# Differential-attention score matmuls: query layout in SBUF and the contraction rows used for the two maps of each head

A Trainium2 kernel in Tile, reviewed for correctness before it was run.

## The reference

~~~python
import math
import jax, jax.numpy as jnp
from jax import lax
import numpy as np
D_MODEL = 1024
BATCH = 1
SEQ = 256
DEPTH = 1
MEM_LEN = 256
DA_HEADS = 8
DA_HEAD_DIM = 64
DA_QK = DA_HEADS * 2 * DA_HEAD_DIM
DA_V = DA_HEADS * 2 * DA_HEAD_DIM
Q_BLOCK = 128
SSD_EXPAND = 2
SSD_INNER = SSD_EXPAND * D_MODEL
SSD_HEAD_DIM = 64
SSD_HEADS = SSD_INNER // SSD_HEAD_DIM
SSD_GROUPS = 4
SSD_HEADS_PER_GROUP = SSD_HEADS // SSD_GROUPS
SSD_STATE = 128
SSD_CONV = 4
SSD_CHUNK = 128
SSD_CONV_DIM = SSD_INNER + 2 * SSD_GROUPS * SSD_STATE
XA_HEADS = 4
XA_HEAD_DIM = D_MODEL // XA_HEADS
D_FF = 2816
N_BRANCH = 2
IN_SIZES = (DA_QK, DA_QK, DA_V, SSD_INNER, SSD_CONV_DIM, SSD_HEADS, N_BRANCH * D_MODEL)
IN_WIDTH = DA_QK + DA_QK + DA_V + SSD_INNER + SSD_CONV_DIM + SSD_HEADS + N_BRANCH * D_MODEL
NORM_EPS = 1e-6
SUBLN_EPS = 1e-5
kernel_name = "hybrid_diffattn_ssd_gated_macaron"
def _rmsnorm(x, g, eps=NORM_EPS):
    xf = x.astype(jnp.float32)
    y = xf * lax.rsqrt(jnp.mean(xf * xf, axis=-1, keepdims=True) + eps)
    return (y * g.astype(jnp.float32)).astype(x.dtype)
def _swiglu(h, w_gu, w_down):
    g, u = jnp.split(h @ w_gu, 2, axis=-1)
    return (jax.nn.silu(g) * u) @ w_down
def _diff_attention(q, k, v, lam):
    b, s = q.shape[0], q.shape[1]
    q1, q2 = q[:, :, :, 0].transpose(0, 2, 1, 3), q[:, :, :, 1].transpose(0, 2, 1, 3)
    k1, k2 = k[:, :, :, 0].transpose(0, 2, 1, 3), k[:, :, :, 1].transpose(0, 2, 1, 3)
    vh = v.transpose(0, 2, 1, 3)
    nblk = s // Q_BLOCK
    scale = DA_HEAD_DIM ** -0.5
    key_pos = jnp.arange(s)
    def blocks(t):
        return t.reshape(b, DA_HEADS, nblk, Q_BLOCK, DA_HEAD_DIM).transpose(2, 0, 1, 3, 4)
    def one_block(args):
        q1b, q2b, start = args
        mask = (start + jnp.arange(Q_BLOCK))[:, None] >= key_pos[None, :]
        def probs(qb, kk):
            sc = jnp.einsum('bhqd,bhkd->bhqk', qb, kk).astype(jnp.float32) * scale
            return jax.nn.softmax(jnp.where(mask, sc, -jnp.inf), axis=-1)
        p = probs(q1b, k1) - lam * probs(q2b, k2)
        return jnp.einsum('bhqk,bhke->bhqe', p.astype(vh.dtype), vh)
    out = lax.map(one_block, (blocks(q1), blocks(q2), jnp.arange(nblk, dtype=jnp.int32) * Q_BLOCK))
    return out.transpose(1, 2, 0, 3, 4).reshape(b, DA_HEADS, s, 2 * DA_HEAD_DIM)
def _segsum(a):
    t = a.shape[-1]
    cs = jnp.cumsum(a, axis=-1)
    seg = cs[..., :, None] - cs[..., None, :]
    return jnp.where(jnp.tril(jnp.ones((t, t), dtype=bool)), seg, -jnp.inf)
def _ssd_chunked(xdt, adt, bm, cm):
    b, s = xdt.shape[0], xdt.shape[1]
    c = s // SSD_CHUNK
    G, R, P, N, Lc = SSD_GROUPS, SSD_HEADS_PER_GROUP, SSD_HEAD_DIM, SSD_STATE, SSD_CHUNK
    X = xdt.astype(jnp.float32).reshape(b, c, Lc, G, R, P)
    A = adt.astype(jnp.float32).reshape(b, c, Lc, G, R).transpose(0, 3, 4, 1, 2)
    Bc = bm.astype(jnp.float32).reshape(b, c, Lc, G, N)
    Cc = cm.astype(jnp.float32).reshape(b, c, Lc, G, N)
    a_cs = jnp.cumsum(A, axis=-1)
    Lmat = jnp.exp(_segsum(A))
    cb = jnp.einsum('bclgn,bcsgn->bgcls', Cc, Bc)
    y_diag = jnp.einsum('bgrcls,bcsgrp->bclgrp', cb[:, :, None] * Lmat, X)
    decay_states = jnp.exp(a_cs[..., -1:] - a_cs)
    states = jnp.einsum('bclgn,bgrcl,bclgrp->bcgrpn', Bc, decay_states, X)
    chunk_end = jnp.pad(a_cs[..., -1], ((0, 0), (0, 0), (0, 0), (1, 0)))
    decay_chunk = jnp.exp(_segsum(chunk_end))
    states = jnp.concatenate([jnp.zeros_like(states[:, :1]), states], axis=1)
    prev_states = jnp.einsum('bgrzc,bcgrpn->bzgrpn', decay_chunk, states)[:, :-1]
    y_off = jnp.einsum('bclgn,bcgrpn,bgrcl->bclgrp', Cc, prev_states, jnp.exp(a_cs))
    return (y_diag + y_off).reshape(b, s, SSD_HEADS, P)
def _depthwise_causal_conv(u, w, bias):
    y = lax.conv_general_dilated(u, w.astype(u.dtype)[:, None, :], window_strides=(1,),
                                 padding=[(SSD_CONV - 1, 0)],
                                 dimension_numbers=('NWC', 'WIO', 'NWC'),
                                 feature_group_count=u.shape[-1])
    return y + bias.astype(u.dtype)
def _layer(x, mem, layer_idx,
           ffn1_pre_g, ffn1_post_g, ffn1_w_gu, ffn1_w_down,
           mix_pre_g, mix_post_g, w_in, b_gate,
           da_lambda_q1, da_lambda_k1, da_lambda_q2, da_lambda_k2, da_subln_g,
           ssd_conv_w, ssd_conv_b, ssd_dt_bias, ssd_A_log, ssd_D, ssd_norm_g,
           w_branch_attn, w_branch_ssd, w_mix_out,
           xa_pre_g, xa_post_g, mem_norm_g, xa_w_q, xa_w_kv, xa_w_o,
           ffn2_pre_g, ffn2_post_g, ffn2_w_gu, ffn2_w_down):
    b, s, _ = x.shape
    x = x + 0.5 * _rmsnorm(_swiglu(_rmsnorm(x, ffn1_pre_g), ffn1_w_gu, ffn1_w_down), ffn1_post_g)
    h = _rmsnorm(x, mix_pre_g)
    cuts = [sum(IN_SIZES[:i + 1]) for i in range(len(IN_SIZES) - 1)]
    q, k, v, z, xbc, dt_raw, gate_logits = jnp.split(h @ w_in, cuts, axis=-1)
    lam_init = 0.8 - 0.6 * math.exp(-0.3 * layer_idx)
    lam = (jnp.exp(jnp.sum(da_lambda_q1 * da_lambda_k1).astype(jnp.float32))
           - jnp.exp(jnp.sum(da_lambda_q2 * da_lambda_k2).astype(jnp.float32)) + lam_init)
    o = _diff_attention(q.reshape(b, s, DA_HEADS, 2, DA_HEAD_DIM),
                        k.reshape(b, s, DA_HEADS, 2, DA_HEAD_DIM),
                        v.reshape(b, s, DA_HEADS, 2 * DA_HEAD_DIM), lam)
    o = _rmsnorm(o, da_subln_g, SUBLN_EPS) * (1.0 - lam_init)
    attn_out = o.transpose(0, 2, 1, 3).reshape(b, s, DA_V) @ w_branch_attn
    xbc = jax.nn.silu(_depthwise_causal_conv(xbc, ssd_conv_w, ssd_conv_b))
    xs, bm, cm = jnp.split(xbc, [SSD_INNER, SSD_INNER + SSD_GROUPS * SSD_STATE], axis=-1)
    dt = jax.nn.softplus(dt_raw.astype(jnp.float32) + ssd_dt_bias.astype(jnp.float32))
    a = -jnp.exp(ssd_A_log.astype(jnp.float32))
    xh = xs.reshape(b, s, SSD_HEADS, SSD_HEAD_DIM)
    y = _ssd_chunked(xh * dt[..., None], a * dt,
                     bm.reshape(b, s, SSD_GROUPS, SSD_STATE), cm.reshape(b, s, SSD_GROUPS, SSD_STATE))
    y = (y + ssd_D.astype(jnp.float32)[:, None] * xh).astype(x.dtype).reshape(b, s, SSD_INNER)
    yg = (y * jax.nn.silu(z)).reshape(b, s, SSD_GROUPS, SSD_INNER // SSD_GROUPS)
    y = _rmsnorm(yg, ssd_norm_g.reshape(SSD_GROUPS, SSD_INNER // SSD_GROUPS), SUBLN_EPS)
    ssd_out = y.reshape(b, s, SSD_INNER) @ w_branch_ssd
    g_attn, g_ssd = jnp.split(jax.nn.sigmoid(gate_logits + b_gate), N_BRANCH, axis=-1)
    mixed = (g_attn * attn_out + g_ssd * ssd_out) @ w_mix_out
    x = x + _rmsnorm(mixed, mix_post_g)
    hq = _rmsnorm(x, xa_pre_g)
    qx = (hq @ xa_w_q).reshape(b, s, XA_HEADS, XA_HEAD_DIM)
    kx, vx = jnp.split(_rmsnorm(mem, mem_norm_g) @ xa_w_kv, 2, axis=-1)
    m = mem.shape[1]
    kx = kx.reshape(b, m, XA_HEADS, XA_HEAD_DIM)
    vx = vx.reshape(b, m, XA_HEADS, XA_HEAD_DIM)
    sc = jnp.einsum('bqhd,bkhd->bhqk', qx, kx).astype(jnp.float32) * (XA_HEAD_DIM ** -0.5)
    p = jax.nn.softmax(sc, axis=-1).astype(vx.dtype)
    xo = jnp.einsum('bhqk,bkhd->bqhd', p, vx).reshape(b, s, D_MODEL) @ xa_w_o
    x = x + _rmsnorm(xo, xa_post_g)
    x = x + 0.5 * _rmsnorm(_swiglu(_rmsnorm(x, ffn2_pre_g), ffn2_w_gu, ffn2_w_down), ffn2_post_g)
    return x
def setup_inputs(seed: int = 0) -> dict:
    key = jax.random.key(seed)
    ks = iter(jax.random.split(key, 48))
    L = DEPTH
    def nrm(shape, scale):
        return scale * jax.random.normal(next(ks), shape, jnp.float32)
    def gain(n):
        return 1.0 + 0.02 * jax.random.normal(next(ks), (L, n), jnp.float32)
    inp = {}
    inp["x"] = nrm((BATCH, SEQ, D_MODEL), 1.0)
    inp["mem"] = nrm((BATCH, MEM_LEN, D_MODEL), 1.0)
    inp["ffn1_pre_g"] = gain(D_MODEL)
    inp["ffn1_post_g"] = gain(D_MODEL)
    inp["ffn1_w_gu"] = nrm((L, D_MODEL, 2 * D_FF), D_MODEL ** -0.5)
    inp["ffn1_w_down"] = nrm((L, D_FF, D_MODEL), D_FF ** -0.5)
    inp["mix_pre_g"] = gain(D_MODEL)
    inp["mix_post_g"] = gain(D_MODEL)
    inp["w_in"] = nrm((L, D_MODEL, IN_WIDTH), D_MODEL ** -0.5)
    inp["b_gate"] = nrm((L, N_BRANCH * D_MODEL), 0.02)
    inp["da_lambda_q1"] = nrm((L, DA_HEAD_DIM), 0.1)
    inp["da_lambda_k1"] = nrm((L, DA_HEAD_DIM), 0.1)
    inp["da_lambda_q2"] = nrm((L, DA_HEAD_DIM), 0.1)
    inp["da_lambda_k2"] = nrm((L, DA_HEAD_DIM), 0.1)
    inp["da_subln_g"] = gain(2 * DA_HEAD_DIM)
    inp["ssd_conv_w"] = nrm((L, SSD_CONV, SSD_CONV_DIM), SSD_CONV ** -0.5)
    inp["ssd_conv_b"] = nrm((L, SSD_CONV_DIM), 0.02)
    u = jax.random.uniform(next(ks), (L, SSD_HEADS), jnp.float32)
    dt0 = jnp.exp(u * (math.log(0.1) - math.log(0.001)) + math.log(0.001))
    inp["ssd_dt_bias"] = dt0 + jnp.log(-jnp.expm1(-dt0))
    inp["ssd_A_log"] = jnp.log(jax.random.uniform(next(ks), (L, SSD_HEADS), jnp.float32, 1.0, 16.0))
    inp["ssd_D"] = 1.0 + nrm((L, SSD_HEADS), 0.1)
    inp["ssd_norm_g"] = gain(SSD_INNER)
    inp["w_branch_attn"] = nrm((L, DA_V, D_MODEL), DA_V ** -0.5)
    inp["w_branch_ssd"] = nrm((L, SSD_INNER, D_MODEL), SSD_INNER ** -0.5)
    inp["w_mix_out"] = nrm((L, D_MODEL, D_MODEL), D_MODEL ** -0.5)
    inp["xa_pre_g"] = gain(D_MODEL)
    inp["xa_post_g"] = gain(D_MODEL)
    inp["mem_norm_g"] = gain(D_MODEL)
    inp["xa_w_q"] = nrm((L, D_MODEL, D_MODEL), D_MODEL ** -0.5)
    inp["xa_w_kv"] = nrm((L, D_MODEL, 2 * D_MODEL), D_MODEL ** -0.5)
    inp["xa_w_o"] = nrm((L, D_MODEL, D_MODEL), D_MODEL ** -0.5)
    inp["ffn2_pre_g"] = gain(D_MODEL)
    inp["ffn2_post_g"] = gain(D_MODEL)
    inp["ffn2_w_gu"] = nrm((L, D_MODEL, 2 * D_FF), D_MODEL ** -0.5)
    inp["ffn2_w_down"] = nrm((L, D_FF, D_MODEL), D_FF ** -0.5)
    return inp
def reference(x, mem, ffn1_pre_g, ffn1_post_g, ffn1_w_gu, ffn1_w_down,
              mix_pre_g, mix_post_g, w_in, b_gate,
              da_lambda_q1, da_lambda_k1, da_lambda_q2, da_lambda_k2, da_subln_g,
              ssd_conv_w, ssd_conv_b, ssd_dt_bias, ssd_A_log, ssd_D, ssd_norm_g,
              w_branch_attn, w_branch_ssd, w_mix_out,
              xa_pre_g, xa_post_g, mem_norm_g, xa_w_q, xa_w_kv, xa_w_o,
              ffn2_pre_g, ffn2_post_g, ffn2_w_gu, ffn2_w_down):
    for l in range(DEPTH):
        x = _layer(x, mem, l,
                   ffn1_pre_g[l], ffn1_post_g[l], ffn1_w_gu[l], ffn1_w_down[l],
                   mix_pre_g[l], mix_post_g[l], w_in[l], b_gate[l],
                   da_lambda_q1[l], da_lambda_k1[l], da_lambda_q2[l], da_lambda_k2[l], da_subln_g[l],
                   ssd_conv_w[l], ssd_conv_b[l], ssd_dt_bias[l], ssd_A_log[l], ssd_D[l], ssd_norm_g[l],
                   w_branch_attn[l], w_branch_ssd[l], w_mix_out[l],
                   xa_pre_g[l], xa_post_g[l], mem_norm_g[l], xa_w_q[l], xa_w_kv[l], xa_w_o[l],
                   ffn2_pre_g[l], ffn2_post_g[l], ffn2_w_gu[l], ffn2_w_down[l])
    return x
_drawn_inputs = setup_inputs
def setup_inputs(seed=0):
    import zlib
    import numpy as np
    out = dict(_drawn_inputs(seed))
    spreads = {}
    factors = {'ffn1_pre_g': 3.081,
     'ffn1_post_g': 4.763,
     'mix_post_g': 4.142,
     'b_gate': 8.0,
     'da_lambda_q1': 8.0,
     'da_subln_g': 6.591,
     'ssd_conv_b': 4.048,
     'ssd_norm_g': 5.494,
     'xa_pre_g': 4.985,
     'xa_post_g': 17.28,
     'mem_norm_g': 3.305,
     'ffn2_pre_g': 28.063,
     'ffn2_post_g': 46.596}
    for name, (base, spread) in spreads.items():
        noise = np.random.default_rng([zlib.crc32(name.encode()), seed]).standard_normal(out[name].shape)
        drawn = base * np.exp(spread * noise) if base else spread * noise
        out[name] = __import__('jax').numpy.asarray(drawn.astype(out[name].dtype))
    for name, factor in factors.items():
        out[name] = (out[name] * factor).astype(out[name].dtype)
    return out
~~~

## The kernel before

This version passed the check below.

Parts that the change does not touch are left out, as marked.

~~~python
from contextlib import ExitStack, contextmanager, nullcontext
import concourse.bass as bass
import concourse.tile as tile
from concourse import mybir
from concourse._compat import with_exitstack
from concourse.masks import make_identity
F32 = mybir.dt.float32
F32R = mybir.dt.float32r
BF16 = mybir.dt.bfloat16
I32 = mybir.dt.int32
AF = mybir.ActivationFunctionType
ALU = mybir.AluOpType
AX = mybir.AxisListType
PSUM = bass.MemoryType.PSUM
DRAM = bass.MemoryType.DRAM
P = 128
S = 256
NT = S // P
D = 1024
KD = D // P
D_FF = 2816
FG = 256
NEG = -3.0e38
NORM_EPS = 1e-6
SUB_EPS = 1e-5
LAM_INIT = 0.2
DA_HEADS = 8
SSD_HEADS = 32
HG = 8
HP = 64
C_Q, C_K, C_V, C_Z, C_X, C_B, C_C, C_DT = 0, 1024, 2048, 3072, 5120, 7168, 7680, 8192
GCH = 416
NSLOT = 9
NRAW = 6
CHP = 100
# ... lines 36 to 53 left out
def tile_hybrid_layer(ctx: ExitStack, tc: tile.TileContext, a: dict, out: bass.AP):
    nc = tc.nc
    V, A, T, G, SY = Engine(tc, nc.vector), Engine(tc, nc.scalar), nc.tensor, nc.gpsimd, nc.sync
    cp = ctx.enter_context(tc.tile_pool(name="const", bufs=1))
    sp = ctx.enter_context(tc.tile_pool(name="small", bufs=3))
    wp = ctx.enter_context(tc.tile_pool(name="wts", bufs=8))
    hp_ = ctx.enter_context(tc.tile_pool(name="hT", bufs=1))
    ps = ctx.enter_context(tc.tile_pool(name="ps", bufs=4, space=PSUM))
    dp = ctx.enter_context(tc.tile_pool(name="dram", bufs=1, space=DRAM))
    def mm_bank(name):
        return ps.tile([P, 512], F32, tag="mm", bufs=2, name=name)
    def ch_bank(name):
        return ps.tile([P, 512], F32, tag="ch", bufs=2, name=name)
    def acc_bank(name):
        return ps.tile([P, 512], F32, tag="acc", bufs=4, name=name)
    def pool(name, bufs=1):
        return tc.tile_pool(name=name, bufs=bufs, reuse_waits="tile")
# ... lines 71 to 78 left out
    def start(key, gen):
        chains[key] = gen
        active.append(key)
        step(key)
    def finish(key):
# ... lines 84 to 89 left out
    x_sb = cp.tile([P, NT, D], F32, name="x_sb")
    for c in range(2):
        SY.dma_start(out=x_sb[:, 0, c * 512:(c + 1) * 512], in_=a["x"][0, :P, c * 512:(c + 1) * 512])
    ident = cp.tile([P, P], F32, name="ident")
    make_identity(nc, ident)
    junk = cp.tile([P, 512], BF16, name="junk")
    def issue_after(after, i):
        return nullcontext() if after is None else tc.issue_after(after[i].ins)
    def wslot(z, name, xtra=None):
        pl, bufs = (wp, NSLOT) if xtra is None else xtra
        return pl.tile([P, 1024], F32R, tag=f"w{z}", bufs=bufs, name=f"w{z}_{name}")
    def wraw(name):
        return wp.tile([P, 1024], F32, tag="raw", bufs=NRAW, name=f"raw_{name}")
# ... lines 103 to 112 left out
    class Weights:
        def __init__(self, parts, nk, width, name, after=None, loaded=(), xtra=None):
            self.kp = 1024 // width
            self.w = []
            n = self.kp * width
            for i in range(nk // self.kp):
                raw = loaded[i] if i < len(loaded) else load(parts, i, self.kp, name)
                hi, lo = (wslot(z, name, xtra[i] if isinstance(xtra, list) else xtra) for z in ("hi", "lo"))
                aft = after[i] if isinstance(after, list) else after
                with issue_after(aft, 0):
                    ah = A.copy(hi[:, :n], raw[:, :n])
                with issue_after(aft, 1):
                    vl = V.tensor_tensor(out=lo[:, :n], in0=raw[:, :n], in1=hi[:, :n].bitcast(F32), op=ALU.subtract)
                self.split = ah, vl
                self.w.append([z[:, :n].rearrange("p (k f) -> p k f", k=self.kp) for z in (hi, lo)])
        def __call__(self, k, f0, f1):
            hi, lo = self.w[k // self.kp]
# ... lines 130 to 134 left out
    RS = (-0.6773502389723005, 0.9603120500050846, -3.180982385939104, 2.9610977020738423)
    RS_MAGIC = float(0x5F1A533F)
    def rstd_of(ss, n, eps, w, name, scale=1.0, ss2=None, part=1.0):
        a, b, c, d = RS
        f = 1.0 / (n * scale * scale * part)
        v = sp.tile([P, w], F32, tag="rs_v", name=f"rsv_{name}")
# ... lines 141 to 145 left out
        y = sp.tile([P, w], F32, tag="rs_y", name=f"rsy_{name}")
        V.tensor_scalar(out=y.bitcast(I32), in0=v.bitcast(I32), scalar1=-0.5, scalar2=RS_MAGIC,
                        op0=ALU.mult, op1=ALU.add)
        q = sp.tile([P, w], F32, tag="rs_q", name=f"rsq_{name}")
# ... lines 150 to 154 left out
        e = sp.tile([P, w], F32, tag="rs_e", name=f"rse_{name}")
        l = sp.tile([P, w], F32, tag="rs_l", name=f"rsl_{name}")
# ... lines 157 to 161 left out
    def split_evac(bank, hi, lo, scale=1.0):
        if scale == 1.0:
            return (A.copy(hi, bank),
                    V.tensor_tensor(out=lo, in0=bank, in1=hi.bitcast(F32), op=ALU.subtract))
        return (A.activation(hi, bank, AF.Copy, scale=scale),
                V.scalar_tensor_tensor(out=lo, in0=bank, scalar=scale, in1=hi.bitcast(F32),
                                       op0=ALU.mult, op1=ALU.subtract))
    def transpose_split(src, hi, lo, t, nk, name, scale=1.0):
        for j in range(nk // 4):
            b = ch_bank(f"tp_{name}{t}{j}")
            for i in range(4):
# ... lines 173 to 179 left out
    def hT_tiles(name):
        return parts(hp_.tile([P, KD, 2, S], F32R, tag="hT", name=f"hT_{name}"))
    HALF = (slice(0, 512), slice(512, 1024))
    def gain(nrm, ap, name):
        g = nrm.tile([P, D], F32, tag="gain", bufs=2, name=f"g_{name}")
        SY.dma_start(out=g, in_=ap.partition_broadcast(P))
        return g
    def norm_tile(nrm, xt, g, t, name, xn=None, early=True):
        s2 = sp.tile([P, 2], F32, tag="ss", name=f"ss_{name}{t}")
        if xn is None:
            xn = nrm.tile([P, D], F32, tag="xn", bufs=2, name=f"xn_{name}{t}")
# ... lines 191 to 202 left out
        return xn, (sq, last)
    def norm_T_tile(nrm, xt, g, hT, t, name, early=True):
        xn, last = norm_tile(nrm, xt, g, t, name, early=early)
        return last, transpose_split(xn, hT[0], hT[1], t, KD, name)
    def post_norm(nrm, acc, g, t, half, name):
        s2 = sp.tile([P, 2], F32, tag="ss", name=f"pss_{name}{t}")
        y = nrm.tile([P, D], F32, tag="xn", bufs=2, name=f"py_{name}{t}")
# ... lines 210 to 223 left out
    def proj_A2(w, hT, f, bank):
# ... lines 225 to 228 left out
        tick()
    def proj_B(w, hT, t, ks, width, bank, k0=0, first=True, last=True):
        for k in ks:
            mm3(bank, hT[0][:, k, t * P:(t + 1) * P], hT[1][:, k, t * P:(t + 1) * P], *w(k - k0, 0, width),
# ... lines 233 to 243 left out
    NG = D_FF // FG
    HOLD = 4
    FIRST = 2
# ... lines 247 to 249 left out
    def ffn(fp, hT, post_g, w_gu, w_down, name, ws, second, nrm, midway=None):
        def hidden(g):
            return [fp.tile([P, 2, S], F32R, name=f"h{z}_{name}{g}", tag=f"h{z}", bufs=HOLD + 1) for z in "hl"]
        def gate_up(g):
            gw, uw = gu_w(w_gu, g, name, (evac, evac) if g < FIRST + 2 else (None, None))
            def both(w, z, bank_of):
                o = fp.tile([P, 2, S], F32, name=f"{z}_{name}{g}", tag=z, bufs=2)
                for f in range(2):
                    b = bank_of(f"{z}{f}_{name}{g}")
                    proj_A2(w, hT, f, b)
                    small = fp.tile([P, S], F32, name=f"{z}s{f}_{name}{g}", tag="small", bufs=3)
                    A.copy(small, b[:, S:])
                    V.tensor_tensor(out=o[:, f, :], in0=b[:, :S], in1=small, op=ALU.add)
                return o
# ... lines 264 to 267 left out
            hh, hl = hidden(g)
            A.copy(hh, s)
            V.tensor_tensor(out=hl, in0=s, in1=hh.bitcast(F32), op=ALU.subtract)
            return hh, hl
        def gate_up_tile(g, ws, h, t):
# ... lines 273 to 275 left out
            s = fp.tile([P, 2, S], F32, name=f"s_{name}{g}{t}", tag="s", bufs=2)[:, 0, :]
# ... lines 277 to 301 left out
        for g in range(FIRST, NG + 1):
# ... lines 303 to 306 left out
            for d in todo + [g - 1]:
                wd = down_w(d)
                if d < NG - HOLD:
                    for t in range(NT):
                        for c in range(2):
                            down(d, wd, t, c)
                else:
                    held.append((d, wd))
            todo = []
        g_bc = gain(nrm, post_g, f"p{name}")
        for t in range(NT):
            for c in range(2):
                for g, wd in held:
                    down(g, wd, t, c)
            yield t, acc[t], g_bc
    mp = ctx.enter_context(tc.tile_pool(name="mix", bufs=1))
    mctx = ExitStack()
    mq = mctx.enter_context(tc.tile_pool(name="mix2", bufs=1))
    nctx = ExitStack()
    nrm = nctx.enter_context(pool("norm1"))
    w_in = a["w_in"][0]
    hT1 = hT_tiles("f1")
    w_gu = a["ffn1_w_gu"][0]
    raw0 = load([cols(w_gu, 0, FG)], 0, 1024 // FG, "f1g0")
    g1 = gain(nrm, a["ffn1_pre_g"][0], "f1")
    with ahead(400):
        first, evac = norm_T_tile(nrm, x_sb[:, 0, :], g1, hT1, 0, "f1", early=False)
    ws = [gu_w(w_gu, 0, "f1", ([first, evac], evac), (raw0,))]
    SY.dma_start(out=x_sb[:, 1, :], in_=a["x"][0, P:, :])
    last = ws[0][1].split
    with ahead(400), issue_after(last, 0), issue_after(last, 1):
        xn1, last = norm_tile(nrm, x_sb[:, 1, :], g1, 1, "f1")
    ws.append(gu_w(w_gu, 1, "f1", (evac, evac)))
    mem_d = dp.tile([D, S], F32, name="mem_d")
    def memory():
        gm = gain(nrm, a["mem_norm_g"][0], "mem")
        for t in range(NT):
            mem = nrm.tile([P, D], F32, tag="xn", bufs=2, name=f"mem{t}")
            SY.dma_start(out=mem, in_=a["mem"][0, t * P:(t + 1) * P, :])
            norm_tile(nrm, mem, gm, t, "mem", mem, early=False)
            for _ in range(8):
                yield
            mT = nrm.tile([P, D], F32, tag="xn", bufs=2, name=f"memT{t}")
            for j in range(2):
                b = ch_bank(f"tp_mem{t}{j}")
                for i in range(4):
                    T.transpose(b[:, i * P:(i + 1) * P], mem[:, (4 * j + i) * P:(4 * j + i + 1) * P], ident)
                A.copy(mT[:, HALF[j]], b)
            SY.dma_start(out=mem_d[:, t * P:(t + 1) * P].rearrange("(k p) t -> p k t", p=P),
                         in_=mT.rearrange("p (k t) -> p k t", k=KD))
    with pool("ffn1") as fp:
        steps = ffn(fp, hT1, a["ffn1_post_g"][0], w_gu, a["ffn1_w_down"][0], "f1", ws, xn1, nrm, memory)
        hT, xns = None, []
        for t, acc_t, g_bc in steps:
            if t == 0:
                hT = hT_tiles("mx")
                gx = gain(nrm, a["mix_pre_g"][0], "mx")
            with ahead(400):
                post_norm(nrm, acc_t, g_bc, t, 0.5, "f1")
                xns.append(norm_tile(nrm, x_sb[:, t, :], gx, t, "mx"))
                if t == 0:
                    transpose_split(xns[0][0], hT[0], hT[1], 0, KD, "mx")
    first = xns[0][1]
    def v_tile(j):
        return mq.tile([P, NT, 512], F32, tag="v", name=f"v{j}", bufs=2)
    def da_vw(j, after=None, xtra=None):
        return Weights([cols(w_in, C_V + j * 512, 512)], KD, 512, f"v{j}", after, xtra=xtra)
    def da_v(w, j, t, v):
        vb = mm_bank(f"vb{j}{t}")
        proj_B(w, hT, t, range(KD), 512, vb)
        A.copy(v[:, t, :], vb)
    w_v = [da_vw(0, None, [None, None, (mq, 2), (mq, 2)]), da_vw(1, first)]
    vs = [v_tile(j) for j in range(2)]
    for t in range(NT):
        for j in range(2):
            da_v(w_v[j], j, t, vs[j])
        if t == 0:
            with ahead(400):
                last = transpose_split(xns[1][0], hT[0], hT[1], 1, KD, "mx")
    nctx.close()
    ap_ctx = ExitStack()
    ap_ = ap_ctx.enter_context(pool("da"))
    U = mp.tile([P, P], F32, name="U")
    G.memset(U, 1.0)
    G.affine_select(out=U, in_=U, pattern=[[1, P]], compare_op=ALU.is_ge, fill=0.0, base=0, channel_multiplier=-1)
    cmask = mp.tile([P, 2, P], F32, name="cmask")
    G.memset(cmask, 0.0)
    G.affine_select(out=cmask[:, 1, :], in_=cmask[:, 1, :], pattern=[[-1, P]], compare_op=ALU.is_ge, fill=NEG, base=0,
                    channel_multiplier=1)
    dtb = mp.tile([P, SSD_HEADS], F32, name="dtb")
    SY.dma_start(out=dtb, in_=a["ssd_dt_bias"][0].partition_broadcast(P))
    an = mp.tile([P, SSD_HEADS], F32, name="an")
    SY.dma_start(out=an, in_=a["ssd_A_log"][0].partition_broadcast(P))
    dD = mp.tile([P, SSD_HEADS], F32, name="dD")
    SY.dma_start(out=dD, in_=a["ssd_D"][0].partition_broadcast(P))
    sub_g = mq.tile([P, P], F32, name="sub_g")
    SY.dma_start(out=sub_g, in_=a["da_subln_g"][0].partition_broadcast(P))
    lamv = mq.tile([P, 4, 64], F32, name="lamv")
    for i, n in enumerate(("da_lambda_q1", "da_lambda_k1", "da_lambda_q2", "da_lambda_k2")):
        SY.dma_start(out=lamv[:, i, :], in_=a[n][0].partition_broadcast(P))
    crow = wraw("crow")[:24, :5 * P].rearrange("f (j p) -> f j p", j=5)
    for j in range(4):
        SY.dma_start(out=crow[:, j, :], in_=a["ssd_conv_w"][0, j].rearrange("(f p) -> f p", p=P))
    SY.dma_start(out=crow[:, 4, :], in_=a["ssd_conv_b"][0].rearrange("(f p) -> f p", p=P))
    cwb = ch_bank("cw_ps")
    for j in range(5):
        T.transpose(cwb[:, j * 24:(j + 1) * 24], crow[:, j, :], ident[:24, :24])
    cw = mp.tile([P, 5, 24], F32, name="cw")
    V.tensor_scalar(out=cw, in0=cwb[:, :120].rearrange("p (j f) -> p j f", j=5), scalar1=0.5, scalar2=None, op0=ALU.mult)
    A.activation(an, an, AF.Exp)
    V.tensor_scalar(out=an, in0=an, scalar1=-1.0, scalar2=None, op0=ALU.mult)
    V.tensor_scalar(out=sub_g, in0=sub_g, scalar1=1.0 - LAM_INIT, scalar2=None, op0=ALU.mult)
    V.tensor_tensor(out=lamv[:, 0::2, :], in0=lamv[:, 0::2, :], in1=lamv[:, 1::2, :], op=ALU.mult)
    ls = sp.tile([P, 2], F32, name="ls")
    V.tensor_reduce(out=ls, in_=lamv[:, 0::2, :], axis=AX.X, op=ALU.add)
    A.activation(ls, ls, AF.Exp)
    nlam = mp.tile([P, 1], F32, name="nlam")
    V.scalar_tensor_tensor(out=nlam, in0=ls[:, 1:2], scalar=-LAM_INIT, in1=ls[:, 0:1], op0=ALU.add, op1=ALU.subtract)
    dtr = mp.tile([P, NT, SSD_HEADS], F32, name="dtr")
    b_gate = a["b_gate"][0]
    G0 = GCH - 32
    sig0 = mp.tile([P, NT, G0], F32, name="sig0")
    gctx = ExitStack()
    gpool = gctx.enter_context(tc.tile_pool(name="gates", bufs=1, side="right", reuse_waits="tile"))
    sig1 = gpool.tile([P, NT, 2 * D - G0], F32, name="sig1")
    def sig(t, c0, c1):
        return sig0[:, t, c0:c1] if c1 <= G0 else sig1[:, t, c0 - G0:c1 - G0]
    def gate_w(j, after=None):
        return Weights([cols(w_in, C_DT + j * GCH, GCH)], KD, GCH, f"gt{j}", after)
    def gate_chunk(w, j, t, bg):
        bank = mm_bank(f"gt{j}{t}")
        proj_B(w, hT, t, range(KD), GCH, bank[:, :GCH])
        g0 = max(0, j * GCH - 32)
        o = 32 if j == 0 else 0
        n = GCH - o
        if j == 0:
            V.tensor_tensor(out=dtr[:, t, :], in0=bank[:, :32], in1=dtb, op=ALU.add)
        sg = sig(t, g0, g0 + n)
        V.tensor_tensor(out=sg, in0=bank[:, o:GCH], in1=bg[:, :n], op=ALU.add)
        A.activation(sg, sg, AF.Tanh, scale=0.5)
    def gate_bias(j):
        g0 = max(0, j * GCH - 32)
        n = GCH - (32 if j == 0 else 0)
        bg = sp.tile([P, GCH], F32, tag="bg", bufs=1, name=f"bg{j}")
        SY.dma_start(out=bg[:, :n], in_=b_gate[g0:g0 + n].partition_broadcast(P))
        return bg
    w_g0, bg0 = gate_w(0, last), gate_bias(0)
    for t in range(NT):
        gate_chunk(w_g0, 0, t, bg0)
    W = NT * SSD_HEADS
    dfl = dtr.rearrange("p t h -> p (t h)")
    e1 = sp.tile([P, W], F32, name="sp_e", bufs=1)
    V.scalar_tensor_tensor(out=e1, in0=dfl, scalar=-1.0, in1=dfl, op0=ALU.mult, op1=ALU.min)
    A.activation(e1, e1, AF.Exp)
    r1 = sp.tile([P, W], F32, name="sp_r", bufs=1)
    V.tensor_scalar(out=r1, in0=e1, scalar1=2.0, scalar2=None, op0=ALU.add)
    V.reciprocal(r1, r1)
    V.tensor_tensor(out=r1, in0=r1, in1=e1, op=ALU.mult)
    u2 = sp.tile([P, W], F32, name="sp_u2", bufs=1)
    V.tensor_tensor(out=u2, in0=r1, in1=r1, op=ALU.mult)
    pl = sp.tile([P, W], F32, name="sp_pl", bufs=1)
    V.tensor_scalar(out=pl, in0=u2, scalar1=1.0 / 17, scalar2=None, op0=ALU.mult)
    for d in (15, 13, 11, 9, 7, 5, 3):
        V.scalar_tensor_tensor(out=pl, in0=pl, scalar=1.0 / d, in1=u2, op0=ALU.add, op1=ALU.mult)
    V.scalar_tensor_tensor(out=pl, in0=pl, scalar=1.0, in1=r1, op0=ALU.add, op1=ALU.mult)
    V.tensor_scalar(out=e1, in0=dfl, scalar1=0.0, scalar2=None, op0=ALU.max)
    dt = mp.tile([P, NT, SSD_HEADS], F32, name="dt")
    V.scalar_tensor_tensor(out=dt.rearrange("p t h -> p (t h)"), in0=pl, scalar=2.0, in1=e1, op0=ALU.mult, op1=ALU.add)
    adt = mp.tile([P, NT, SSD_HEADS], F32, name="adt")
    V.tensor_tensor(out=adt, in0=dt, in1=an.unsqueeze(1).to_broadcast([P, NT, SSD_HEADS]), op=ALU.mult)
    def cumulate():
        yield
        csb = ch_bank("cs_ps")
        for t in range(NT):
            T.matmul(csb[:, t * 32:(t + 1) * 32], U, adt[:, t, :], start=True, stop=True)
        cs = mp.tile([P, NT, SSD_HEADS], F32, name="cs")
        V.tensor_copy(cs, csb[:, :W].rearrange("p (t h) -> p t h", t=NT))
        yield
        ctb = ch_bank("cst_ps")
        for t in range(NT):
            T.transpose(ctb[:SSD_HEADS, t * P:(t + 1) * P], cs[:, t, :], ident)
        csT = ap_.tile([SSD_HEADS, S], F32, name="csT")
        V.tensor_copy(csT, ctb[:SSD_HEADS, :S])
        cs_d = dp.tile([SSD_HEADS, S], F32, name="cs_d")
        SY.dma_start(out=cs_d, in_=csT)
        ecs = mp.tile([P, SSD_HEADS], F32, name="ecs")
        A.activation(ecs, cs[:, 1, :], AF.Exp)
        return cs, cs_d, ecs
    acc = new_acc("at")
    qzs = []
    for i in range(2):
        qz = ap_.tile([P, 2, 2, S], F32, name=f"qz{i}")
        G.memset(qz[0:64, :, 1, :], 0.0)
        G.memset(qz[64:128, :, 0, :], 0.0)
        qzs.append(qz)
    def da_q(j, after=None):
        qb = proj_A(Weights([cols(w_in, C_Q + j * 256, 256)], KD, 256, f"q{j}", after), hT, f"q{j}")
        A.copy(qzs[j % 2][0:64, :, 0, :], qb[0:64])
        A.copy(qzs[j % 2][64:128, :, 1, :], qb[64:128])
    def da_k(j, after=None):
        kb = proj_A(Weights([cols(w_in, C_K + j * 256, 256)], KD, 256, f"k{j}", after), hT, f"k{j}")
        kT = ap_.tile([P, 2, S], F32, tag="kT", name=f"kT{j}", bufs=2)
        A.copy(kT, kb)
        return kT
    def da_unit(j, u, qz, kT, hs, t):
        nk = P * (t + 1)
        nh = len(hs)
        n = nh * 2
        sb = ch_bank(f"sc{j}{u}")
        sv = sb.rearrange("p (n k) -> p n k", n=n)
        for i, h in enumerate(hs):
            for m in range(2):
                T.matmul(sv[:, 2 * i + m, :], qz[:, h, m, t * P:(t + 1) * P], kT[:, h, :nk], start=True, stop=True)
        e = ap_.tile([P, n, nk], F32, tag="e", name=f"e{j}{u}", bufs=3)
        msk = cmask.rearrange("p b k -> p (b k)")[:, 256 - nk:]
        V.tensor_tensor(out=e, in0=sv, in1=msk.unsqueeze(1).to_broadcast([P, n, nk]), op=ALU.add)
        mx = sp.tile([P, n], F32, tag="mx", name=f"mx{j}{u}")
        V.tensor_reduce(out=mx, in_=e, axis=AX.X, op=ALU.max)
        V.tensor_scalar(out=mx, in0=mx, scalar1=-0.125, scalar2=None, op0=ALU.mult)
        sm = sp.tile([P, n], F32, tag="sm", name=f"sm{j}{u}")
        for i in range(n):
            A.activation(e[:, i, :], e[:, i, :], AF.Exp, bias=mx[:, i:i + 1], scale=0.125, accum_out=sm[:, i:i + 1])
        V.reciprocal(sm, sm)
        for i in range(nh):
            V.tensor_scalar(out=e[:, 2 * i + 1, :], in0=e[:, 2 * i + 1, :], scalar1=sm[:, 2 * i + 1:2 * i + 2],
                            scalar2=nlam[:, 0:1], op0=ALU.mult, op1=ALU.mult)
            V.scalar_tensor_tensor(out=e[:, 2 * i, :], in0=e[:, 2 * i, :], scalar=sm[:, 2 * i:2 * i + 1],
                                   in1=e[:, 2 * i + 1, :], op0=ALU.mult, op1=ALU.add)
        return e
    def da_pT(j, u, e, hs, t):
        ptb = ch_bank(f"pt{j}{u}")
        for i in range(len(hs)):
            for b in range(t + 1):
                n = i * (t + 1) + b
                T.transpose(ptb[:, n * P:(n + 1) * P], e[:, 2 * i, b * P:(b + 1) * P], ident)
        pT = ap_.tile([P, 2, P], F32, tag="pT", name=f"pT{j}{u}", bufs=3)
        A.copy(pT, ptb[:, :256].rearrange("p (n q) -> p n q", n=2))
        return pT
    def da_chain(j, qz, kT, v):
        units = [(0, (0, 1), 0), (1, (0,), 1), (2, (1,), 1)]
        es, pTs = [], []
        for u, hs, t in units[:2]:
            es.append(da_unit(j, u, qz, kT, hs, t))
        yield
        es.append(da_unit(j, 2, qz, kT, *units[2][1:]))
        yield
        yield
        for u, hs, t in units[:2]:
            pTs.append(da_pT(j, u, es[u], hs, t))
        yield
        pTs.append(da_pT(j, 2, es[2], *units[2][1:]))
        yield
        ob = ch_bank(f"ob{j}")
        ov = ob.rearrange("p (t h e) -> p t h e", t=2, h=2)
        for h in range(2):
            T.matmul(ov[:, 0, h, :], pTs[0][:, h, :], v[:, 0, h * P:(h + 1) * P], start=True, stop=True)
        for h in range(2):
            for b in range(2):
                T.matmul(ov[:, 1, h, :], pTs[1 + h][:, b, :], v[:, b, h * P:(h + 1) * P], start=b == 0, stop=b == 1)
        ss = sp.tile([P, 4], F32, tag="oss", name=f"oss{j}")
        og = ob.rearrange("p (n e) -> p n e", n=4)
        on = ap_.tile([P, 4, P], F32, tag="on", name=f"on{j}", bufs=1)
        V.tensor_tensor(out=on, in0=og, in1=sub_g.unsqueeze(1).to_broadcast([P, 4, P]), op=ALU.mult)
        for i in range(4):
            A.activation(junk[:, :P], og[:, i, :], AF.Square, accum_out=ss[:, i:i + 1])
        r = rstd_of(ss, P, SUB_EPS, 4, f"o{j}")
        V.tensor_tensor(out=on, in0=on, in1=r.unsqueeze(2).to_broadcast([P, 4, P]), op=ALU.mult)
        yield
        yield
        yield
        yield
        tb = ch_bank(f"ot{j}")
        tv = tb.rearrange("p (h t q) -> p h t q", h=2, t=2)
        for t in range(NT):
            for h in range(2):
                T.transpose(tv[:, h, t, :], on[:, 2 * t + h, :], ident)
        oh = ap_.tile([P, 2, S], F32R, tag="oh", name=f"oh{j}", bufs=2)
        ol = ap_.tile([P, 2, S], F32R, tag="ol", name=f"ol{j}", bufs=2)
        split_evac(tb.rearrange("p (h q) -> p h q", h=2), oh, ol)
        return oh, ol
    def da_out(j):
        o = finish(("a", j))
        w = Weights([a["w_branch_attn"][0, j * 256:(j + 1) * 256, :]], 2, D, f"wb{j}")
        for t in range(NT):
            for c in range(2):
                acc_rows(acc, w, o[0], o[1], 0, t, c, j == 0, j == 3)
            tick()
    def conv(dp_, bv, f0, dst, name):
        th = dp_.tile([P, 2, S], F32, tag="th", name=f"th_{name}", bufs=2)
        A.copy(th, bv)
        for i in range(2):
            f = f0[i]
            o = dst[:, i, :]
            A.activation(o, bv[:, i, :], AF.Identity, bias=cw[:, 4, f:f + 1], scale=cw[:, 3, f:f + 1])
            for s in (1, 2, 3):
                V.scalar_tensor_tensor(out=o[:, s:], in0=th[:, i, :S - s], scalar=cw[:, 3 - s, f:f + 1],
                                       in1=o[:, s:], op0=ALU.mult, op1=ALU.add)
        A.activation(th, dst, AF.Tanh)
        V.scalar_tensor_tensor(out=dst, in0=th, scalar=1.0, in1=dst, op0=ALU.add, op1=ALU.mult)
    def ssd_bc(dp_, g):
        wbc = Weights([cols(w_in, C_B + g * P, P), cols(w_in, C_C + g * P, P)], KD, 256, f"bc{g}")
        bcT = dp_.tile([P, 2, S], F32, tag="bcT", name=f"bcT{g}", bufs=2)
        conv(dp_, proj_A(wbc, hT, f"bc{g}"), (16 + g, 20 + g), bcT, f"b{g}")
        return bcT
    def ssd_xs(dp_, g, i, xsT):
        w = Weights([cols(w_in, C_X + g * 512 + i * 256, 256)], KD, 256, f"xs{g}{i}")
        conv(dp_, proj_A(w, hT, f"xs{g}{i}"), (g * 4 + 2 * i, g * 4 + 2 * i + 1), xsT[:, 2 * i:2 * i + 2, :], f"x{g}{i}")
    def ssd_z(g, t, w, sz):
        zb = mm_bank(f"z{g}{t}")
        proj_B(w, hT, t, range(KD), 512, zb)
        A.activation(sz[:, t, :], zb, AF.Tanh, scale=0.5)
        V.scalar_tensor_tensor(out=sz[:, t, :], in0=sz[:, t, :], scalar=1.0, in1=zb, op0=ALU.add, op1=ALU.mult)
    def ssd_chain(dp_, g, xsT, bcT, sz):
        hs = slice(g * HG, (g + 1) * HG)
        csbc = dp_.tile([P, HG, S], F32, tag="csbc", name=f"csbc{g}")
        SY.dma_start(out=csbc, in_=cs_d[g * HG:(g + 1) * HG, :].partition_broadcast(P))
        ng = dp_.tile([P, 512], F32, tag="ng", name=f"ng{g}")
        SY.dma_start(out=ng, in_=a["ssd_norm_g"][0, g * 512:(g + 1) * 512].partition_broadcast(P))
        dec = sp.tile([P, HG], F32, tag="dec", name=f"dec{g}")
        V.tensor_tensor(out=dec, in0=csbc[:, :, P - 1], in1=cs[:, 0, hs], op=ALU.subtract)
        A.activation(dec, dec, AF.Exp)
        cb = ch_bank(f"cb{g}")
        for t in range(NT):
            T.matmul(cb[:, t * P:(t + 1) * P], bcT[:, 0, t * P:(t + 1) * P], bcT[:, 1, t * P:(t + 1) * P],
                     start=True, stop=True)
        T.transpose(cb[:, 2 * P:3 * P], bcT[:, 0, 0:P], ident)
        cbm = dp_.tile([P, NT, P], F32, tag="cbm", name=f"cbm{g}")
        V.tensor_tensor(out=cbm, in0=cb[:, :S].rearrange("p (t l) -> p t l", t=NT),
                        in1=U.unsqueeze(1).to_broadcast([P, NT, P]), op=ALU.mult)
        btok = dp_.tile([P, P], F32, tag="btok", name=f"btok{g}")
        A.copy(btok, cb[:, 2 * P:3 * P])
        yh = dp_.tile([P, 4, S], F32R, tag="yh", name=f"yh{g}")
        yl = dp_.tile([P, 4, S], F32R, tag="yl", name=f"yl{g}")
        state = dp_.tile([P, 512], F32, tag="state", name=f"state{g}")
        def decays(t):
            M = dp_.tile([P, HG, P], F32, tag="M", name=f"M{g}{t}", bufs=2)
            for h in range(HG):
                A.activation(M[:, h, :], csbc[:, h, t * P:(t + 1) * P], AF.Relu,
                             bias=cs[:, t, g * HG + h:g * HG + h + 1], scale=-1.0)
            A.activation(M, M, AF.Exp, scale=-1.0)
            V.tensor_tensor(out=M, in0=M, in1=cbm[:, t, :].unsqueeze(1).to_broadcast([P, HG, P]), op=ALU.mult)
            return M
        def steps(t):
            xt = ch_bank(f"xt{g}{t}")
            for i in range(4):
                T.transpose(xt[:, i * P:(i + 1) * P], xsT[:, i, t * P:(t + 1) * P], ident)
            xv = xt.rearrange("p (h e) -> p h e", h=HG)
            xdt = dp_.tile([P, HG, HP], F32, tag="xdt", name=f"xdt{g}{t}")
            V.tensor_tensor(out=xdt, in0=xv, in1=dt[:, t, hs].unsqueeze(2).to_broadcast([P, HG, HP]), op=ALU.mult)
            xdc = None
            if t == 0:
                xdc = dp_.tile([P, HG, HP], F32, tag="xdc", name=f"xdc{g}")
                V.tensor_tensor(out=xdc, in0=xdt, in1=dec.unsqueeze(2).to_broadcast([P, HG, HP]), op=ALU.mult)
            y = dp_.tile([P, HG, HP], F32, tag="y", name=f"y{g}{t}", bufs=2)
            V.tensor_tensor(out=y, in0=xv, in1=dD[:, hs].unsqueeze(2).to_broadcast([P, HG, HP]), op=ALU.mult)
            return xdt, y, xdc
        def inner(t, M, xdt, y):
            yb = ch_bank(f"yb{g}{t}")
            for h in range(HG):
                T.matmul(yb[:, h * HP:(h + 1) * HP], M[:, h, :], xdt[:, h, :], start=True, stop=True)
            V.tensor_tensor(out=y, in0=yb.rearrange("p (h e) -> p h e", h=HG), in1=y, op=ALU.add)
        def finished(t, y):
            y2 = y.rearrange("p h e -> p (h e)")
            V.scalar_tensor_tensor(out=y2, in0=y2, scalar=0.5, in1=sz[:, t, :], op0=ALU.mult, op1=ALU.mult)
            ss = sp.tile([P, 1], F32, tag="yss", name=f"yss{g}{t}")
            A.activation(junk, y2, AF.Square, accum_out=ss)
            r = rstd_of(ss, 512, SUB_EPS, 1, f"y{g}{t}")
            V.scalar_tensor_tensor(out=y2, in0=y2, scalar=r[:, 0:1], in1=ng, op0=ALU.mult, op1=ALU.mult)
            return y2
        xdt0, y0, xdc = steps(0)
        M0 = decays(0)
        yield
        yield
        stb = ch_bank(f"st{g}")
        T.matmul(stb, btok, xdc.rearrange("p h e -> p (h e)"), start=True, stop=True)
        A.copy(state, stb)
        yield
        inner(0, M0, xdt0, y0)
        f0 = finished(0, y0)
        M1 = decays(1)
        xdt1, y1, _ = steps(1)
        yield
        yo = ch_bank(f"yo{g}")
        T.matmul(yo, bcT[:, 1, P:2 * P], state, start=True, stop=True)
        yf = dp_.tile([P, HG, HP], F32, tag="xdc", name=f"yf{g}")
        V.tensor_tensor(out=yf, in0=yo.rearrange("p (h e) -> p h e", h=HG),
                        in1=ecs[:, hs].unsqueeze(2).to_broadcast([P, HG, HP]), op=ALU.mult)
        V.tensor_tensor(out=y1, in0=y1, in1=yf, op=ALU.add)
        yield
        yield
        inner(1, M1, xdt1, y1)
        f1 = finished(1, y1)
        transpose_split(f0, yh, yl, 0, 4, f"y{g}")
        ydone[g, 0] = yh, yl
        yield
        yield
        yield
        yield
        yield
        transpose_split(f1, yh, yl, 1, 4, f"y{g}")
        ydone[g, 1] = yh, yl
    ydone = {}
    def ssd_ws(g):
# ... lines 710 to 719 left out
    def chain_a(j):
        start(("a", j), da_chain(j, qzs[j % 2], kts[j], vs[j // 2][:, :, j % 2 * 256:(j % 2 + 1) * 256]))
    kts = {}
    def gates(j):
# ... lines 724 to 744 left out
    with pool("ssd") as dp_:
# ... lines 746 to 749 left out
        for g in range(4):
            bcT = ssd_bc(dp_, g)
            xsT = dp_.tile([P, 4, S], F32, tag="xsT", name=f"xsT{g}", bufs=2)
# ... lines 753 to 755 left out
            sz = dp_.tile([P, NT, 512], F32, tag="sz", name=f"sz{g}", bufs=2)
# ... lines 757 to 789 left out
    memT = (xp.tile([P, KD, S], F32R, tag="mh", name="mTh"), xp.tile([P, KD, S], F32R, tag="ml", name="mTl"))
# ... lines 791 to 796 left out
    def xa_pair(tag, name, bufs):
        return [xp.tile([P, 2, S], F32R, tag=f"{tag}{z}", name=f"{name}{z}", bufs=bufs) for z in "hl"]
# ... lines 799 to 812 left out
    for t, acc_t in square(a["w_mix_out"][0], mT, "mo"):
        if t == 0:
            g_pr = gain(nrm, a["xa_pre_g"][0], "xa")
        with ahead(400):
            post_norm(nrm, acc_t, g_po, t, 1.0, "mx")
            xns.append(norm_tile(nrm, x_sb[:, t, :], g_pr, t, "xa"))
    xa_k(0)
    wv = xa_vw(0, xns[0][1])
# ... lines 821 to 826 left out
    def xa_q(h):
        qb = proj_A(Weights([cols(a["xa_w_q"][0], h * 256, 256)], KD, 256, f"xq{h}", xns[1][1]), hT, f"xq{h}")
        qT = xa_pair("xq", f"xq{h}", 1)
        split_evac(qb, *qT)
        return qT
    xoT = (xp.tile([P, KD, S], F32R, tag="mh", name="xoh"), xp.tile([P, KD, S], F32R, tag="ml", name="xol"))
    def xa_chain(h, qT):
        yield
        yield
        sb = ch_bank(f"xs{h}")
        sv = sb.rearrange("p (t m) -> p t m", t=2)
        for t in range(NT):
            for i in range(2):
                mm3(sv[:, t, :], *(z[:, i, t * P:(t + 1) * P] for z in qT), *(z[:, i, :] for z in kxs[h]),
                    i == 0, i == 1)
        mx = sp.tile([P, 2], F32, tag="xmx", name=f"xmx{h}")
        V.tensor_reduce(out=mx, in_=sv, axis=AX.X, op=ALU.max)
        V.tensor_scalar(out=mx, in0=mx, scalar1=-0.0625, scalar2=None, op0=ALU.mult)
        sm = sp.tile([P, 2], F32, tag="xsm", name=f"xsm{h}")
        e = xp.tile([P, NT, S], F32, tag="xe", name=f"xe{h}", bufs=2)
        for t in range(NT):
            A.activation(e[:, t, :], sv[:, t, :], AF.Exp, bias=mx[:, t:t + 1], scale=0.0625, accum_out=sm[:, t:t + 1])
        V.reciprocal(sm, sm)
        for t in range(NT):
# ... lines 851 to 907 left out
_INS = ['x', 'mem', 'ffn1_pre_g', 'ffn1_post_g', 'ffn1_w_gu', 'ffn1_w_down', 'mix_pre_g', 'mix_post_g', 'w_in', 'b_gate',
# ... lines 909 to 912 left out
def kernel(**inputs):
# ... lines 914 to 918 left out
    for name in _INS:
        v = _np.ascontiguousarray(inputs[name])
        arrays[f"in_{name}_dram"] = v
        args[name] = nc.dram_tensor(f"in_{name}_dram", v.shape, mybir.dt.from_np(v.dtype), kind="ExternalInput").ap()
    out = nc.dram_tensor("out_0_dram", (1, S, D), F32, kind="ExternalOutput").ap()
# ... lines 924 to 928 left out
~~~

## The change

Each 128-row block of projected queries holds the two 64-wide maps of one head, one above the other. The earlier version spread them into a zero-padded tile so that every score matmul contracted over 128 rows. This version keeps the queries as they leave the projection, in one `[P, 2, S]` tile written by one copy, and selects a map by slicing partitions 0–63 or 64–127 of both `qz` and `kT`. That removes the memsets, one of the two ScalarE copies per projection and half of the query buffer.

~~~diff
--- before.py
+++ after.py
@@ -494,16 +494,12 @@
         return cs, cs_d, ecs
     acc = new_acc("at")
     qzs = []
     for i in range(2):
-        qz = ap_.tile([P, 2, 2, S], F32, name=f"qz{i}")
-        G.memset(qz[0:64, :, 1, :], 0.0)
-        G.memset(qz[64:128, :, 0, :], 0.0)
-        qzs.append(qz)
+        qzs.append(ap_.tile([P, 2, S], F32, name=f"q{i}"))
     def da_q(j, after=None):
         qb = proj_A(Weights([cols(w_in, C_Q + j * 256, 256)], KD, 256, f"q{j}", after), hT, f"q{j}")
-        A.copy(qzs[j % 2][0:64, :, 0, :], qb[0:64])
-        A.copy(qzs[j % 2][64:128, :, 1, :], qb[64:128])
+        A.copy(qzs[j % 2], qb)
     def da_k(j, after=None):
         kb = proj_A(Weights([cols(w_in, C_K + j * 256, 256)], KD, 256, f"k{j}", after), hT, f"k{j}")
         kT = ap_.tile([P, 2, S], F32, tag="kT", name=f"kT{j}", bufs=2)
         A.copy(kT, kb)
@@ -515,9 +511,10 @@
         sb = ch_bank(f"sc{j}{u}")
         sv = sb.rearrange("p (n k) -> p n k", n=n)
         for i, h in enumerate(hs):
             for m in range(2):
-                T.matmul(sv[:, 2 * i + m, :], qz[:, h, m, t * P:(t + 1) * P], kT[:, h, :nk], start=True, stop=True)
+                rows = slice(m * 64, (m + 1) * 64)
+                T.matmul(sv[:, 2 * i + m, :], qz[rows, h, t * P:(t + 1) * P], kT[rows, h, :nk], start=True, stop=True)
         e = ap_.tile([P, n, nk], F32, tag="e", name=f"e{j}{u}", bufs=3)
         msk = cmask.rearrange("p b k -> p (b k)")[:, 256 - nk:]
         V.tensor_tensor(out=e, in0=sv, in1=msk.unsqueeze(1).to_broadcast([P, n, nk]), op=ALU.add)
         mx = sp.tile([P, n], F32, tag="mx", name=f"mx{j}{u}")
~~~

## The check

The check is the build for the chip, then a run in the instruction-level simulator with its race detector on. The run must end, and the outputs must be finite and agree with the reference within bounds. The ways it can end:

A. it passes
B. a data race: two accesses to the same memory (SBUF, PSUM or DRAM) that nothing orders, a PSUM bank conflict among them
C. a semaphore race: a wait that different increments can meet, or an increment or clear that is not ordered with a wait and can change what the wait sees
D. deadlock or hang: instructions wait on each other for ever, whether the build finds the cycle, the simulator stops, or the run times out
E. NaN or inf turns up in an output or on the way
F. wrong values: finite, but they differ from the reference by more than the check allows
G. a read of memory that was never written or still holds another tile's data, or an access out of bounds
H. the build refuses the kernel: no space, an operand or instruction that the hardware rules do not allow, or a check of the builder such as low-precision accumulation
I. the chip stops the program with an error

## The review, before the run

**Layout and algebra.** `da_q` projects 256 columns, which are two heads of 2×64. Block `h` of `qb` is head `2j+h`, and partition `m*64+d` is map `m`. The old code read `qb[0:64]` as map 0 and `qb[64:128]` as map 1. `rows = slice(m * 64, (m + 1) * 64)` selects the same data, and `kT` has the same layout. The dropped products were multiplications by zero, so the scores are mathematically unchanged.

**Shapes and initialisation.** `A.copy(qzs[j % 2], qb)` writes all of `[P, 2, S]`, as `A.copy(kT, kb)` already does. Nothing unwritten is read once the memsets go. The stationary slice is `[64, 128]`, the moving slice is `[64, nk]` and the output is `[128, nk]`. Operand starts of 0 and 64 are legal row-tile positions, and both operands start on the same partition. A refusal by the builder is unlikely.

**Slots.** The two query tiles have distinct names, `q0` and `q1`, in the `bufs=1` pool `da`, as `qz0` and `qz1` did. Each takes 2 KiB per partition instead of 4 KiB, so space improves. Rewriting `qzs[j % 2]` for `j+2` waits on the score matmuls of `j` through Tile's tracking, as before. No semaphore is written by hand.

**PSUM columns and flags.** Unit 0 writes four outputs of 128 columns. Units 1 and 2 each write two outputs of 256 columns. Each unit therefore fills exactly one 512-column bank. Every matmul is its own group with `start=True, stop=True`. A later start clears bits but not data, and no open sum shares the bank. The mask add reads `sv` only after all these matmuls, a RAW dependency that Tile tracks.

**PE against PE in that bank: least trusted.** Before the change every score matmul used all 128 rows, so consecutive ones passed through the same row groups. Now `m=0` occupies array rows 0–63 and `m=1` rows 64–127. The two are issued back to back with no wait in the code and write disjoint columns of the same `sb` bank, across all four partition quadrants.

The Trainium skill, "TensorE: Matmul & The Clock Gate", describes matmuls on different row tiles as running concurrently, starting about 4 ns apart. In-order completion does not remove that overlap. The Trainium skill, "PSUM — Partial Sum Buffer", says different row tiles may not write one bank at the same time and that software must synchronise them. It reports a collision error at four or more fp32 columns and wrong sums at one or two. The widths here are 128 and 256, so every pair in every `da_unit` qualifies: units 0, 1 and 2 for each of `j = 0..3`. Disjoint columns do not help, because the hazard is per bank and quadrant.

The remaining question is whether something inserts an order. Both writers are on one engine, and dependency tracking may treat PE program order as sufficient and emit no wait. The zero padding supplied that order structurally by forcing a full-height contraction. If Tile serialises same-bank writes even within PE, the change passes.

**Other paths.** `da_pT`, the `ob` matmuls and the `tb` transposes still use 128 rows. The `crow` transposes use 24 rows starting at partition 0 and all share one row tile. The softmax path is untouched. No new infinity can arise: `NEG` is added once in fp32 and the row maximum is subtracted inside the `Exp` activation.

**Repair if needed.** Put `m=0` and `m=1` in different banks, or keep the full-height padded contraction.

Chances: A 35%, B 53%, C 1%, D 1%, E 1%, F 3%, G 1%, H 3%, I 2%.

Forecast: B

## The result

The version failed with a data race.

~~~text
PsumBankConflict: PSUM bank conflict (core 0): PE WRITE(sc00_2476) and the earlier PE WRITE(sc00_2476) both use PSUM bank 1, partitions 0-31, and nothing orders them: the earlier instruction is PE instruction #1347 and engine PE is only synchronized with PE instructions through #1333. PSUM collision: two Tensor Engine matmuls from different row tiles (stationary operands at SBUF partitions 0 and 64, tiling mode 64x128) write the same PSUM bank quadrant (partitions 0-127 and 0-127) without ordering. The PE array runs different row tiles of one tiling mode concurrently; on trn2 this is NRT error 1004 (PSUM_COLLISION) at 4 or more fp32 columns per matmul and silently wrong sums at 1-2 columns. Order the two with a semaphore wait, or put them on different banks. (neuron-cc's scheduler fences such pairs, in a pass concourse does not run; Tile serializes the accesses to each PSUM bank.)
Prior Instruction I-2477 :  PE Matmult wait:S[Activation_49]>=192 out=[dt.float32@sc00_2476_set:[[512, 128], [1, 128]]] in=[dt.float32@kT0_2474_set:[[512, 64], [1, 128]], dt.float32@q0_2349_set:[[512, 64], [1, 128]]] start_tensor_calc=True stop_tensor_calc=True tile_size=(64, 128) tile_position=(0, 0) 
Current Instruction I-2478 :  PE Matmult out=[dt.float32@sc00_2476_set+128:[[512, 128], [1, 128]]] in=[dt.float32@kT0_2474_set+32768:[[512, 64], [1, 128]], dt.float32@q0_2349_set+32768:[[512, 64], [1, 128]]] start_tensor_calc=True stop_tensor_calc=True tile_size=(64, 128) tile_position=(64, 0) 
~~~

## The repair

A later version passed the same check. Against the failing version:

~~~diff
--- before.py
+++ after.py
@@ -498,31 +498,31 @@
         qzs.append(ap_.tile([P, 2, S], F32, name=f"q{i}"))
     def da_q(j, after=None):
         qb = proj_A(Weights([cols(w_in, C_Q + j * 256, 256)], KD, 256, f"q{j}", after), hT, f"q{j}")
         A.copy(qzs[j % 2], qb)
     def da_k(j, after=None):
         kb = proj_A(Weights([cols(w_in, C_K + j * 256, 256)], KD, 256, f"k{j}", after), hT, f"k{j}")
         kT = ap_.tile([P, 2, S], F32, tag="kT", name=f"kT{j}", bufs=2)
         A.copy(kT, kb)
         return kT
-    def da_unit(j, u, qz, kT, hs, t):
+    def da_unit(j, u, qz, kT, hs, t, banks):
         nk = P * (t + 1)
         nh = len(hs)
         n = nh * 2
-        sb = ch_bank(f"sc{j}{u}")
-        sv = sb.rearrange("p (n k) -> p n k", n=n)
+        sv = [b[:, u % 2 * 256:(u % 2 + 1) * 256].rearrange("p (n k) -> p n k", n=nh) for b in banks]
         for i, h in enumerate(hs):
-            for m in range(2):
-                rows = slice(m * 64, (m + 1) * 64)
-                T.matmul(sv[:, 2 * i + m, :], qz[rows, h, t * P:(t + 1) * P], kT[rows, h, :nk], start=True, stop=True)
+            for m, rows in enumerate((slice(0, 64), slice(64, 128))):
+                T.matmul(sv[m][:, i, :], qz[rows, h, t * P:(t + 1) * P], kT[rows, h, :nk], start=True, stop=True)
         e = ap_.tile([P, n, nk], F32, tag="e", name=f"e{j}{u}", bufs=3)
         msk = cmask.rearrange("p b k -> p (b k)")[:, 256 - nk:]
-        V.tensor_tensor(out=e, in0=sv, in1=msk.unsqueeze(1).to_broadcast([P, n, nk]), op=ALU.add)
+        for m in range(2):
+            V.tensor_tensor(out=e.rearrange("p (i m) k -> p i m k", m=2)[:, :, m, :], in0=sv[m],
+                            in1=msk.unsqueeze(1).to_broadcast([P, nh, nk]), op=ALU.add)
         mx = sp.tile([P, n], F32, tag="mx", name=f"mx{j}{u}")
         V.tensor_reduce(out=mx, in_=e, axis=AX.X, op=ALU.max)
         V.tensor_scalar(out=mx, in0=mx, scalar1=-0.125, scalar2=None, op0=ALU.mult)
         sm = sp.tile([P, n], F32, tag="sm", name=f"sm{j}{u}")
         for i in range(n):
             A.activation(e[:, i, :], e[:, i, :], AF.Exp, bias=mx[:, i:i + 1], scale=0.125, accum_out=sm[:, i:i + 1])
         V.reciprocal(sm, sm)
         for i in range(nh):
             V.tensor_scalar(out=e[:, 2 * i + 1, :], in0=e[:, 2 * i + 1, :], scalar1=sm[:, 2 * i + 1:2 * i + 2],
@@ -536,22 +536,24 @@
             for b in range(t + 1):
                 n = i * (t + 1) + b
                 T.transpose(ptb[:, n * P:(n + 1) * P], e[:, 2 * i, b * P:(b + 1) * P], ident)
         pT = ap_.tile([P, 2, P], F32, tag="pT", name=f"pT{j}{u}", bufs=3)
         A.copy(pT, ptb[:, :256].rearrange("p (n q) -> p n q", n=2))
         return pT
     def da_chain(j, qz, kT, v):
         units = [(0, (0, 1), 0), (1, (0,), 1), (2, (1,), 1)]
         es, pTs = [], []
+        banks = [ch_bank(f"sc{j}0{m}") for m in range(2)]
         for u, hs, t in units[:2]:
-            es.append(da_unit(j, u, qz, kT, hs, t))
-        yield
-        es.append(da_unit(j, 2, qz, kT, *units[2][1:]))
+            es.append(da_unit(j, u, qz, kT, hs, t, banks))
+        yield
+        banks = [ch_bank(f"sc{j}2{m}") for m in range(2)]
+        es.append(da_unit(j, 2, qz, kT, *units[2][1:], banks))
         yield
         yield
         for u, hs, t in units[:2]:
             pTs.append(da_pT(j, u, es[u], hs, t))
         yield
         pTs.append(da_pT(j, 2, es[2], *units[2][1:]))
         yield
         ob = ch_bank(f"ob{j}")
         ov = ob.rearrange("p (t h e) -> p t h e", t=2, h=2)
~~~

## Which parts matter

Each of these was run through the same check:

- the repair without its part at lines 511 to 519 (from `sb = ch_bank(f"sc{j}{u}")`) of the failing version: failed with a data race, as before

## Why

**The fault.** The failing version splits the contraction by partition and keeps both halves in one PSUM bank:

`rows = slice(m * 64, (m + 1) * 64)`
`T.matmul(sv[:, 2 * i + m, :], qz[rows, h, t * P:(t + 1) * P], kT[rows, h, :nk], start=True, stop=True)`

`sv` is a view of the single tile `sb = ch_bank(f"sc{j}{u}")`. With `m=0` the stationary operand `qz[rows, ...]` starts at partition 0, and with `m=1` it starts at partition 64. The two matmuls are different row tiles, yet both write all 128 partitions of the same bank.

**The message against the code.** The bank's tile is `sc00`, so `j=0` and `u=0`. I-2477 writes column offset 0, which is `sv[:, 0, :]` with `i=0, m=0`. I-2478 writes offset 128, which is `sv[:, 1, :]` with `i=0, m=1`. The operand offset +32768 is 64 partitions × 512 elements, the start of the second slice. The tool prints `tile_position=(0, 0)` and `tile_position=(64, 0)`.

I-2477 carries a wait on `Activation_49`; I-2478 carries none. The tool finds PE synchronised only through #1333, while the earlier write is #1347, so the two are unordered. Disjoint columns do not matter, because the check is per bank and quadrant. The run stops at the first pair of the first unit. By the same code, every other `m=0`/`m=1` pair in units 0, 1 and 2 meets the same condition, at a width of 128 or 256 columns.

Before the change, `qz[:, h, m, ...]` contracted over all 128 partitions with half of them zero. There was one full-height tile and no second row tile to collide with. The memsets thus did more than zero unused rows.

**The repair.** `sv` becomes a list of two views, one per bank, and the matmul writes `sv[m][:, i, :]`. Rows 0–63 go only to `sv[0]` and rows 64–127 only to `sv[1]`, so within a pair of tiles no bank receives two row tiles. Units 0 and 1 share one pair, using columns 0–255 and 256–511 (`u % 2 * 256`). Unit 2 takes a new pair. Within a pair of banks this removes the condition itself and does not merely hide it from the check.

The two-pass mask add is needed because the scores now lie in two separate `ch_bank` tiles. It writes them back into `e` in the old `(i m)` order, so the softmax code stays as it was. Writing the row slices with `enumerate` has no bearing on the fault.

**What the part run shows.** Without the part at lines 511 to 519, the race is back. The new `banks` parameter and the extra `ch_bank` calls therefore do nothing alone: `da_unit` would still write one `sb`. That part was removed as a whole, so the run does not separate the bank split from the mask add. The reasoning above gives the cure to the bank split.

**Not settled.** The tool text says that "Tile serializes the accesses to each PSUM bank", yet I-2478 shows no wait. One reading is that program order on one engine counted as enough; nothing shown confirms it. A semaphore wait between the two matmuls, the tool's other suggestion, was not run. Putting `m` in the outer loop of a one-bank version would still leave at least one unordered pair in each unit, at the change of `m` (not run).

## On a chip

Yes, it would do harm on trn2. The Trainium skill page "PSUM — Partial Sum Buffer" reports that two TensorE writes from different row tiles of one mode into one bank and quadrant raise error 1004 at four or more fp32 columns, and the widths here are 128 and 256. The tool message says the same; no chip run of this kernel is shown.

## The review in hindsight

The forecast was right and named the mechanism, the pair and the cure. The deciding step was to set "`m=0` occupies array rows 0–63 and `m=1` rows 64–127" beside the fact that both write "the same `sb` bank". It then refused to let disjoint columns or in-order completion excuse the overlap.

It left one question open, whether something inserts an order, and gave 35% to a pass for that. The result closes it for this pair: the second matmul carries no wait.

The suggested repair, "Put `m=0` and `m=1` in different banks", is what the later version does. The review did not weigh its cost. `ch_bank` has `bufs=2`, so one pair of banks fills the whole tag. The passing version has units 0 and 1 share a pair by halves.

## What to carry to other kernels

When a change slices the contraction of a matmul to fewer than 128 partitions, write down the start partition of each stationary operand. Matmuls of one tiling mode with different starts are different row tiles that may run at once, so list the PSUM bank and quadrants each one writes. If two of one tiling mode share a bank and quadrant, disjoint columns and program order on TensorE do not make them safe: check that each row tile writes its own bank or that a wait or an explicit drain orders the two, and check again wherever a bank is reused by another row tile. Zero padding that is about to be removed may have been what kept every matmul at full height.
